# Rebalancing engine work and issue order in the first projection, gates and recurrence phases

A Trainium2 kernel in raw Bass, reviewed for correctness before it was run.

## The reference

~~~python
import math
import jax, jax.numpy as jnp
from jax import lax
import numpy as np
D_MODEL = 1024
BATCH = 1
SEQ = 2048
DEPTH = 1
HEAD_DIM = 64
MIX_WIDTH = D_MODEL
RWKV_WIDTH = MIX_WIDTH // 2
ATTN_WIDTH = MIX_WIDTH - RWKV_WIDTH
RWKV_HEADS = RWKV_WIDTH // HEAD_DIM
ATTN_Q_HEADS = ATTN_WIDTH // HEAD_DIM
ATTN_KV_HEADS = 2
ATTN_GROUP = ATTN_Q_HEADS // ATTN_KV_HEADS
DECAY_LORA = 64
ICLR_LORA = 64
GATE_LORA = 128
N_DIRS = 2
WINDOW = 128
BLOCK = 128
REL_BUCKETS = 32
REL_MAX_DIST = 128
D_FF = ((8 * D_MODEL // 3 + 127) // 128) * 128
CONV_WIDTH = 3
NORM_EPS = 1e-6
LNX_EPS = 64e-5
RWKV_SPLITS = [RWKV_WIDTH, 2 * RWKV_WIDTH, 3 * RWKV_WIDTH,
               3 * RWKV_WIDTH + DECAY_LORA, 3 * RWKV_WIDTH + DECAY_LORA + ICLR_LORA]
RWKV_COLS = 3 * RWKV_WIDTH + DECAY_LORA + ICLR_LORA + GATE_LORA
KV_COLS = ATTN_KV_HEADS * HEAD_DIM
ATTN_COLS = ATTN_WIDTH + 2 * KV_COLS
N_IN = RWKV_COLS + ATTN_COLS
kernel_name = "hybrid_rwkv7_swa_convglu_encoder"
def rms_norm(x, g, eps=NORM_EPS):
    xf = x.astype(jnp.float32)
    y = xf * lax.rsqrt(jnp.mean(xf * xf, axis=-1, keepdims=True) + eps)
    return (y * g.astype(jnp.float32)).astype(x.dtype)
def t5_bucket(rel):
    nb = REL_BUCKETS // 2
    max_exact = nb // 2
    ret = jnp.where(rel > 0, nb, 0)
    n = jnp.abs(rel)
    large = max_exact + (jnp.log(jnp.maximum(n, 1).astype(jnp.float32) / max_exact)
                         / math.log(REL_MAX_DIST / max_exact) * (nb - max_exact)).astype(jnp.int32)
    large = jnp.minimum(large, nb - 1)
    return ret + jnp.where(n < max_exact, n, large)
def rwkv7_step(S, inp):
    r, w, k, v, a, b = inp
    sa = jnp.einsum('dbhvk,dbhk->dbhv', S, a)
    S = S * w[..., None, :] + sa[..., None] * b[..., None, :] + v[..., :, None] * k[..., None, :]
    y = jnp.einsum('dbhvk,dbhk->dbhv', S, r)
    return S, y
def rwkv7_bidir(p, mu_prev, mu_next, w0, w2, a0, a2, g2, k_k, k_a, r_k, lnx_w, lnx_b):
    B, T, _ = p.shape
    H, N, C = RWKV_HEADS, HEAD_DIM, RWKV_WIDTH
    pf = p.astype(jnp.float32)
    prev = jnp.pad(pf, ((0, 0), (1, 0), (0, 0)))[:, :-1]
    nxt = jnp.pad(pf, ((0, 0), (0, 1), (0, 0)))[:, 1:]
    pf = pf + mu_prev * (prev - pf) + mu_next * (nxt - pf)
    r, k, v, xw, xa, xg = jnp.split(pf, RWKV_SPLITS, axis=-1)
    w_raw = w0[:, None, None, :] + jnp.einsum('btr,drc->dbtc', jnp.tanh(xw), w2)
    decay = jnp.exp(-jnp.exp(-jax.nn.softplus(-w_raw) - 0.5))
    iclr = jax.nn.sigmoid(a0[:, None, None, :] + jnp.einsum('btr,drc->dbtc', xa, a2))
    gate = jax.nn.sigmoid(xg) @ g2
    heads = lambda t: t.reshape(t.shape[:-1] + (H, N))
    kk = heads(k * k_k)
    kk = kk * lax.rsqrt(jnp.sum(kk * kk, axis=-1, keepdims=True) + 1e-12)
    kd = k[None] * (1.0 + (iclr - 1.0) * k_a)
    b = heads(iclr) * kk[None]
    def dirs(t):
        t = jnp.stack([t[0], jnp.flip(t[1], axis=1)])
        return jnp.moveaxis(t, 2, 0)
    shared = lambda t: jnp.broadcast_to(t[None], (N_DIRS,) + t.shape)
    xs = (dirs(shared(heads(r))), dirs(heads(decay)), dirs(heads(kd)),
          dirs(shared(heads(v))), dirs(shared(-kk)), dirs(b))
    S0 = jnp.zeros((N_DIRS, B, H, N, N), jnp.float32)
    _, y = lax.scan(rwkv7_step, S0, xs)
    y = jnp.moveaxis(y, 0, 2)
    y = y[0] + jnp.flip(y[1], axis=1)
    mu = jnp.mean(y, axis=-1, keepdims=True)
    var = jnp.mean(jnp.square(y - mu), axis=-1, keepdims=True)
    y = ((y - mu) * lax.rsqrt(var + LNX_EPS)).reshape(B, T, C) * lnx_w + lnx_b
    bonus = jnp.sum(heads(r) * heads(kd[0] + kd[1]) * r_k, axis=-1, keepdims=True) * heads(v)
    return ((y + bonus.reshape(B, T, C)) * gate).astype(p.dtype)
def banded_attention(q, k, v, q_gain, k_gain, rel_bias, sink):
    B, T, _ = q.shape
    nb = T // BLOCK
    q = rms_norm(q.reshape(B, T, ATTN_Q_HEADS, HEAD_DIM), q_gain)
    k = rms_norm(k.reshape(B, T, ATTN_KV_HEADS, HEAD_DIM), k_gain)
    v = v.reshape(B, T, ATTN_KV_HEADS, HEAD_DIM)
    qb = q.reshape(B, nb, BLOCK, ATTN_KV_HEADS, ATTN_GROUP, HEAD_DIM)
    def windows(t):
        tp = jnp.pad(t, ((0, 0), (BLOCK, BLOCK), (0, 0), (0, 0)))
        tp = tp.reshape(B, nb + 2, BLOCK, ATTN_KV_HEADS, HEAD_DIM)
        return jnp.concatenate([tp[:, :-2], tp[:, 1:-1], tp[:, 2:]], axis=2)
    kw, vw = windows(k), windows(v)
    s = jnp.einsum('bnqhgd,bnkhd->bnhgqk', qb, kw).astype(jnp.float32) * (HEAD_DIM ** -0.5)
    q_off = jnp.arange(BLOCK)[:, None]
    k_off = jnp.arange(3 * BLOCK)[None, :] - BLOCK
    rel = k_off - q_off
    bias = rel_bias[t5_bucket(rel)].astype(jnp.float32)
    bias = jnp.transpose(bias, (2, 0, 1)).reshape(ATTN_KV_HEADS, ATTN_GROUP, BLOCK, 3 * BLOCK)
    k_pos = jnp.arange(nb)[:, None] * BLOCK + k_off
    valid = (jnp.abs(rel) <= WINDOW)[None] & ((k_pos >= 0) & (k_pos < T))[:, None, :]
    s = jnp.where(valid[None, :, None, None], s + bias, -jnp.inf)
    sink_l = sink.astype(jnp.float32).reshape(ATTN_KV_HEADS, ATTN_GROUP)[None, None, :, :, None, None]
    m = jnp.maximum(jnp.max(s, axis=-1, keepdims=True), sink_l)
    pr = jnp.exp(s - m)
    denom = jnp.sum(pr, axis=-1, keepdims=True) + jnp.exp(sink_l - m)
    o = jnp.einsum('bnhgqk,bnkhd->bnqhgd', (pr / denom).astype(v.dtype), vw)
    return o.reshape(B, T, ATTN_WIDTH)
def conv_glu(h, w_up, conv_w, conv_b, w_down):
    T = h.shape[1]
    u = h @ w_up
    pad = CONV_WIDTH // 2
    up = jnp.pad(u, ((0, 0), (pad, pad), (0, 0)))
    u = sum(up[:, i:i + T] * conv_w[i] for i in range(CONV_WIDTH)) + conv_b
    g, val = jnp.split(u, 2, axis=-1)
    return (jax.nn.silu(g) * val) @ w_down
def setup_inputs(seed: int = 0) -> dict:
    key = jax.random.key(seed)
    ks = jax.random.split(key, 26)
    L, C = DEPTH, RWKV_WIDTH
    nrm = lambda k, shape, s: jax.random.normal(k, shape, jnp.float32) * s
    return {
        "x": nrm(ks[0], (BATCH, SEQ, D_MODEL), 1.0),
        "g_mix": 1.0 + nrm(ks[1], (L, D_MODEL), 0.02),
        "w_in": nrm(ks[2], (L, D_MODEL, N_IN), D_MODEL ** -0.5),
        "mu_prev": jax.random.uniform(ks[3], (L, RWKV_COLS), jnp.float32, 0.0, 0.5),
        "mu_next": jax.random.uniform(ks[4], (L, RWKV_COLS), jnp.float32, 0.0, 0.5),
        "w0": jax.random.uniform(ks[5], (L, N_DIRS, C), jnp.float32, -6.5, -1.0),
        "w2": nrm(ks[6], (L, N_DIRS, DECAY_LORA, C), 0.1),
        "a0": nrm(ks[7], (L, N_DIRS, C), 0.3),
        "a2": nrm(ks[8], (L, N_DIRS, ICLR_LORA, C), 0.5 * ICLR_LORA ** -0.5),
        "g2": nrm(ks[9], (L, GATE_LORA, C), GATE_LORA ** -0.5),
        "k_k": 0.85 + nrm(ks[10], (L, C), 0.05),
        "k_a": 1.0 + nrm(ks[11], (L, C), 0.05),
        "r_k": nrm(ks[12], (L, RWKV_HEADS, HEAD_DIM), 0.1),
        "lnx_w": 1.0 + nrm(ks[13], (L, C), 0.02),
        "lnx_b": nrm(ks[14], (L, C), 0.01),
        "q_gain": 1.0 + nrm(ks[15], (L, HEAD_DIM), 0.02),
        "k_gain": 1.0 + nrm(ks[16], (L, HEAD_DIM), 0.02),
        "rel_bias": nrm(ks[17], (REL_BUCKETS, ATTN_Q_HEADS), 0.3),
        "sink": nrm(ks[18], (L, ATTN_Q_HEADS), 0.5),
        "w_out": nrm(ks[19], (L, MIX_WIDTH, D_MODEL), MIX_WIDTH ** -0.5),
        "g_ffn": 1.0 + nrm(ks[20], (L, D_MODEL), 0.02),
        "w_up": nrm(ks[21], (L, D_MODEL, 2 * D_FF), D_MODEL ** -0.5),
        "conv_w": nrm(ks[22], (L, CONV_WIDTH, 2 * D_FF), CONV_WIDTH ** -0.5),
        "conv_b": nrm(ks[23], (L, 2 * D_FF), 0.01),
        "w_down": nrm(ks[24], (L, D_FF, D_MODEL), D_FF ** -0.5),
    }
def reference(x, g_mix, w_in, mu_prev, mu_next, w0, w2, a0, a2, g2, k_k, k_a, r_k, lnx_w, lnx_b,
              q_gain, k_gain, rel_bias, sink, w_out, g_ffn, w_up, conv_w, conv_b, w_down):
    for l in range(DEPTH):
        h = rms_norm(x, g_mix[l])
        proj = h @ w_in[l]
        p_rwkv = proj[..., :RWKV_COLS]
        q = proj[..., RWKV_COLS:RWKV_COLS + ATTN_WIDTH]
        k = proj[..., RWKV_COLS + ATTN_WIDTH:RWKV_COLS + ATTN_WIDTH + KV_COLS]
        v = proj[..., RWKV_COLS + ATTN_WIDTH + KV_COLS:]
        y_rwkv = rwkv7_bidir(p_rwkv, mu_prev[l], mu_next[l], w0[l], w2[l], a0[l], a2[l], g2[l],
                             k_k[l], k_a[l], r_k[l], lnx_w[l], lnx_b[l])
        y_attn = banded_attention(q, k, v, q_gain[l], k_gain[l], rel_bias, sink[l])
        x = x + jnp.concatenate([y_rwkv, y_attn], axis=-1) @ w_out[l]
        x = x + conv_glu(rms_norm(x, g_ffn[l]), w_up[l], conv_w[l], conv_b[l], w_down[l])
    return x
_drawn_inputs = setup_inputs
def setup_inputs(seed=0):
    import zlib
    import numpy as np
    out = dict(_drawn_inputs(seed))
    spreads = {}
    factors = {'g_mix': 3.504,
     'w2': 4.276,
     'lnx_w': 28.062,
     'lnx_b': 60.821,
     'q_gain': 8.0,
     'k_gain': 8.0,
     'rel_bias': 7.87,
     'sink': 8.0,
     'g_ffn': 12.647,
     'conv_b': 24.917}
    for name, (base, spread) in spreads.items():
        noise = np.random.default_rng([zlib.crc32(name.encode()), seed]).standard_normal(out[name].shape)
        drawn = base * np.exp(spread * noise) if base else spread * noise
        out[name] = __import__('jax').numpy.asarray(drawn.astype(out[name].dtype))
    for name, factor in factors.items():
        out[name] = (out[name] * factor).astype(out[name].dtype)
    return out
~~~

## The kernel before

This version passed the check below.

Parts that the change does not touch are left out, as marked.

~~~python
from contextlib import ExitStack
import numpy as np
import concourse.bass as bass
from concourse import mybir
ALU = mybir.AluOpType
ACT = mybir.ActivationFunctionType
AX_X = mybir.AxisListType.X
F32 = mybir.dt.float32
F32R = mybir.dt.float32r
P = 128
T = 2048
DM = 1024
KD = DM // P
NT = 512
TN = T // NT
HD = 64
RW = 512
RU = RW // P
R_TILES = 14
AH = 8
L = 64
NCH = T // L
NB = T // P
FT = 22
EPS = 1e-6
LNX_EPS = 64e-5
KAPPA = float(np.exp(-0.5))
NEG = -1e30
CONST_COLS = dict(ident=128, heads_ones=128, all_ones=128)
MASK_COLS = dict(halves=2, both0=128, both1=128, running0=128, running1=128)
# ... lines 31 to 58 left out
def semaphores(nc, ctx, phase, names):
    return {n: ctx.enter_context(nc.semaphore(f"{phase}_{n}")) for n in names}
# ... lines 61 to 71 left out
STEP = 16
BIAS_COPIES = STEP + P // STEP - 1
# ... lines 74 to 84 left out
def first_block(nc, K):
    QK = AH // 2 + 1
    MT = QK + 1
    ITEMS = TN * MT
    AHEAD = (TN - 1) * MT + 1
    BIAS = {AHEAD: range(0, 2), AHEAD + 1: range(2, 5), AHEAD + 2: range(5, 8)}
    SCALE = {3: range(0, 2), 4: range(2, 5), 5: range(5, 8)}
    HIGH = {4: range(0, 4), 5: range(4, 8)}
    with ExitStack() as ctx:
        sb = lambda n, s, t=F32: ctx.enter_context(nc.sbuf_tensor("first_" + n, s, t))
        ps = lambda n, s: ctx.enter_context(nc.psum_tensor("first_" + n, s, F32))
        S = semaphores(nc, ctx, "first", [
# ... lines 97 to 130 left out
        with nc.Block() as block:
            @block.sync
            def _(sp):
                def load_x(n, ks):
                    for k in ks:
                        done(sp, "low", (n - 1) * KD + k + 1)
                        sp.dma_start(xt[:, k], K.d["xT"][:, k, toks(n)]).then_inc(S[f"x_in{k}"], 16)
                def load_w(g):
                    done(sp, "w_lo", g - 1)
                    sp.dma_start(w[:, g % 2], K.d["w_attn"][g % MT]).then_inc(S[f"w_in{g % 2}"], 16)
# ... lines 141 to 144 left out
                sp.dma_start(outside, K.d["outside"]).then_inc(S["rb_in"], 16)
                sp.dma_start(relb[:, :], K.d["rel_bias"]).then_inc(S["rb_in"], 16)
                load_w(0)
                load_w(1)
                load_w(2)
                sp.wait_ge(S["bias_copied"], 1)
                sp.dma_start(K.bias_rows, row.unsqueeze(1).to_broadcast([AH, BIAS_COPIES, 512])).then_inc(
                    S["bias_out"], 16)
                def body(g, n, m):
                    if 2 <= g + 3 < ITEMS:
                        load_w(g + 3)
                    if m == 0 and n + 1 < TN:
                        load_x(n + 1, range(KD))
                    if m >= 1 and is_qk(g - 1) and m - 1 < QK - 1:
                        q = g - 1
                        done(sp, "normed", qk_count(q) + 1)
                        sp.dma_start(K.q_dram[:, m - 1, toks(n)], raw[:, q % 2]).then_inc(
                            S[f"q_saved{q % 2}"], 16)
                    if g in BIAS:
                        done(sp, "low", TN * KD)
                        done(sp, "x_summed", KD + TN - 1)
                        load_bias(K, sp, S["bias_in"], BIAS[g])
                    if g == AHEAD + 2:
# ... lines 168 to 225 left out
            def _(act):
                def squares(n, ks):
                    for k in ks:
                        done(act, f"x_in{k}", 16 * (n + 1))
# ... lines 230 to 234 left out
                        else:
                            done(act, "x_added", (n - 1) * (KD - 1) + max(k - 2, 1))
                        nc.scalar.activation(sq[:, k % 2], xt[:, k], ACT.Square).then_inc(S["x_squared"], 1)
                def root(n):
                    done(act, "x_summed", KD + n)
                    done(act, "scaled", n * KD)
                    nc.scalar.activation(inv[:, :], p_ss[:, :], ACT.Sqrt, scale=1.0 / DM,
                                         bias=K.vec("eps")).then_inc(S["x_rooted"], 1)
                def high(n, ks):
                    for k in ks:
                        done(act, "scaled", n * KD + k + 1)
                        nc.scalar.activation(K.h_hi[:, k, toks(n)], xt[:, k], ACT.Copy,
                                             scale=K.vec("g_mix", k)).then_inc(S["high"], 1)
                def split(g):
                    done(act, f"w_in{g % 2}", 16 * (g // 2 + 1))
                    done(act, "projected", g - 1)
                    nc.scalar.copy(w_hi[:, g % 2], w[:, g % 2]).then_inc(S["w_hi"], 1)
                def head_root(g):
# ... lines 253 to 255 left out
                    nc.scalar.activation(head_inv[:, g % 2], p_heads[:, g % 2], ACT.Sqrt, scale=1.0 / HD,
                                         bias=K.vec("eps")).then_inc(S["rooted"], 1)
                def copy_v(g):
                    n = g // MT
# ... lines 260 to 264 left out
                def take(g):
# ... lines 266 to 271 left out
                    elif g >= 2:
                        done(act, "turned", (g - 2) // MT + 1)
                    nc.scalar.copy(raw[:, g % 2], p_proj[:, g % 2]).then_inc(S["copied"], 1)
                    if is_qk(g):
                        done(act, "summed", qk_count(g) - 1)
                        nc.scalar.activation(head_sq[:, g % 2], p_proj[:, g % 2], ACT.Square).then_inc(
                            S["squared"], 1)
                act.wait_ge(S["const_in"], 32)
                squares(0, range(KD))
                root(0)
                split(0)
                high(0, range(KD))
                def body(g, n, m):
                    if g + 1 < ITEMS:
                        split(g + 1)
                    if n + 1 < TN and m in (1, 2):
                        squares(n + 1, range(4 * (m - 1), 4 * m))
                    if g >= 1:
                        head_root(g - 1) if is_qk(g - 1) else copy_v(g - 1)
                    if n + 1 < TN and m >= 4:
                        high(n + 1, HIGH[m])
                    take(g)
                    if n + 1 < TN and m == 2:
                        root(n + 1)
                slots(act, body)
                copy_v(ITEMS - 1)
            @block.gpsimd
            def _(pool):
                tt = nc.gpsimd.tensor_tensor
                def scale(n, ks):
                    for k in ks:
                        done(pool, "x_inverted", n + 1)
                        tt(xt[:, k], xt[:, k], inv[:, :], ALU.mult).then_inc(S["scaled"], 1)
                def split(g):
                    done(pool, "w_hi", g + 1)
# ... lines 307 to 317 left out
            def _(dve):
                def invert(n):
                    done(dve, "x_rooted", n + 1)
                    nc.vector.reciprocal(inv[:, :], inv[:, :]).then_inc(S["x_inverted"], 1)
                def added(n, ks):
                    for k in ks:
                        if k == 0:
# ... lines 325 to 350 left out
                dve.wait_ge(S["const_in"], 32)
                nc.vector.tensor_scalar(q_gain[:, :], K.vec("q_gain"), -HD ** -0.5, None, ALU.mult).then_inc(
                    S["gained"], 1)
                dve.wait_ge(S["gained"], 1)
                invert(0)
                dve.wait_ge(S["bias_row"], 1)
                nc.vector.tensor_scalar(row, p_row[0:AH, :], -1.0, None, ALU.mult).then_inc(S["bias_copied"], 1)
                low(0, range(KD))
                def body(g, n, m):
                    if n + 1 < TN and m in (1, 2):
                        added(n + 1, range(4 * (m - 1), 4 * m))
                    if n + 1 < TN and m == 3:
                        invert(n + 1)
                    if n + 1 < TN and m >= 4:
                        low(n + 1, HIGH[m])
                    if g >= 1 and is_qk(g - 1):
                        normed(g - 1)
                slots(dve, body)
        end_phase(nc, S)
def end_phase(nc, sems):
    nc.clear_and_free_semaphores(list(sems.values()))
    nc.all_engine_barrier()
def attention_block(nc, K):
    HH = AH // 2
    HW = HH // 2
    W = 3 * P
    ITEMS = NB * AH
    PB = 2 * HH
    GROUPS = ITEMS // HH
    SCALE, TURN, WEIGH = 5, 7, 9
    with ExitStack() as ctx:
        sb = lambda n, s: ctx.enter_context(nc.sbuf_tensor("attention_" + n, s, F32))
        ps = lambda n, s: ctx.enter_context(nc.psum_tensor("attention_" + n, s, F32))
        S = semaphores(nc, ctx, "attention", [
# ... lines 385 to 422 left out
        with nc.Block() as block:
# ... lines 424 to 517 left out
            @block.gpsimd
            def _(pool):
                def scale(i, b, h):
                    if not last_of_group(i):
# ... lines 522 to 524 left out
            def _(dve):
                nc.vector.tensor_scalar(nsink[:, :], K.vec("sink"), -1.0, None, ALU.mult)
                nc.vector.tensor_scalar(s_sb[:, :, W], K.vec("sink"), -1.0, None, ALU.mult).then_inc(
                    S["sink_set"], 1)
                dve.wait_ge(S["sink_set"], 1)
                def score(i, b, h):
# ... lines 531 to 536 left out
                    nc.vector.tensor_tensor_reduce(
                        s_sb[:, h, lo:hi], p_s[:, i % 3, lo:hi], bias[:, h, lo:hi], 1.0, nsink[:, h:h + 1],
                        ALU.add, ALU.min, least[:, b % 2, h:h + 1]).then_inc(S["biased"], 1)
                def invert(i, b, h):
                    if last_of_group(i):
# ... lines 542 to 544 left out
                        if b >= 2:
                            scaled(dve, i - 2 * AH - 1)
                            scaled(dve, i - 2 * AH)
                        nc.vector.reciprocal(halves(inv), halves(den)).then_inc(
                            S["inverted"], 1)
                def copy(i, b, h):
# ... lines 551 to 562 left out
def rwkv_project_block(nc, K):
    RKV = 3 * RU
    with ExitStack() as ctx:
        sb = lambda n, s, t=F32: ctx.enter_context(nc.sbuf_tensor("rwkv_project_" + n, s, t))
        S = semaphores(nc, ctx, "rwkv_project", ["padded", "keep_a", "keep_set", "w_in", "w_hi", "w_lo"]
# ... lines 568 to 578 left out
        p_proj = ctx.enter_context(nc.psum_tensor("p_rwkv", [P, 2, TN, NT], F32))
# ... lines 580 to 582 left out
        with nc.Block() as block:
# ... lines 584 to 657 left out
            def _(dve):
# ... lines 659 to 663 left out
                for b in range(2):
                    nc.vector.memset(raw[:, b, 0:T + 2:T + 1], 0.0).then_inc(S["padded"], 1)
                nc.vector.tensor_scalar(keep[:, :], mu_p, -1.0, 1.0, ALU.mult, ALU.add).then_inc(S["keep_a"], 1)
                dve.wait_ge(S["keep_a"], 1)
# ... lines 668 to 692 left out
                        S[f"mixed2{b}"], 1)
                pairs(dve, tile)
        end_phase(nc, S)
GATES = ("csum0", "b1_0", "kd_0", "kk", "csum1", "b1_1", "kd_1")
GATE = {n: slice(RU * j, RU * j + RU) for j, n in enumerate(GATES)}
def gates_block(nc, K):
    CN = NT // L
    TT = NT // P
    ITEMS = 2 * RU
    RAW_AT = {0: 1, ITEMS + 3: 2, 2 * ITEMS + 3: 3}
    ROOTS_AT = {4: 0, ITEMS + 2: 1, 2 * ITEMS - 1: 2, 3 * ITEMS - 1: 3}
    SUMS_AT = {5: 0, ITEMS + 2: 1, 2 * ITEMS - 1: 2, 3 * ITEMS - 1: 3}
    UNIT_AT = {6: 0, ITEMS + 2: 1, 2 * ITEMS - 1: 2, 3 * ITEMS - 1: 3}
    IRING = 9
    with ExitStack() as ctx:
        sb = lambda n, s: ctx.enter_context(nc.sbuf_tensor("gates_" + n, s, F32))
        ps = lambda n, s: ctx.enter_context(nc.psum_tensor("gates_" + n, s, F32))
        S = semaphores(nc, ctx, "gates", [
            "tok_lora", "iclr_lora", "ss", "csum", "sig", "iclr", "sq", "log", "inv", "row", "kk", "b1",
            "ones", "less", "csum_out", "keep", "kd", "kn", "w_in", "k_in0", "k_in1", "saved0", "saved1"])
        lora = K.lora
        tri = sb("tri", [P, 2, P])
        row = sb("row", [P, T])
# ... lines 716 to 730 left out
        def done(eng, name, n):
            if n > 0:
                eng.wait_ge(S[name], n)
        def out_free(eng, n):
            if n >= 2:
                eng.wait_ge(S[f"saved{n % 2}"], 16 * len(GATES) if n % 2 == 0 else 32)
        with nc.Block() as block:
            @block.sync
            def _(sp):
                src = K.rkv.rearrange("c p m t -> p c (m t)")
                dst = K.gates.rearrange("c p m t -> p c (m t)")
                def load(n):
                    sp.dma_start(keys[:, n % 2].rearrange("p c m t -> p c (m t)"),
                                 src[:, n * CN:(n + 1) * CN, RU * L:2 * RU * L]).then_inc(
                        S[f"k_in{n % 2}"], 16)
                load(0)
                load(1)
                for n in range(TN):
# ... lines 749 to 782 left out
                    save("csum1", "kd_1")
                sp.wait_ge(S["saved0"], 16 * (len(GATES) + 2))
                sp.wait_ge(S["saved1"], 64)
            @block.tensor
            def _(pe):
# ... lines 788 to 793 left out
                def running(g, n, i, d, t):
                    done(pe, "sig", g + 1)
                    done(pe, "csum_out", g - 1)
                    for u in range(RU):
                        mm = pe.matmul(p_csum[:, g % 2, u], sig[:, g % 2, u * P:(u + 1) * P], tri[:, d],
                                       start=True, stop=True)
                    mm.then_inc(S["csum"], 1)
                for g, (n, i, d, j) in enumerate(items):
                    done(pe, "row", n + 1)
# ... lines 803 to 813 left out
                        running(g - 1, *items[g - 1])
                    if g in SUMS_AT:
                        sums(SUMS_AT[g])
                running(len(items) - 1, *items[-1])
            @block.scalar
            def _(act):
                at = columns_at(MASK_COLS)[0]["running0"][0]
                act.dma_start(tri[:, :, :].rearrange("p d t -> p (d t)"),
                              K.d["masks"][:, at:at + 2 * P]).then_inc(S["w_in"], 16)
                def roots(n):
                    for u in range(0, RU, 2):
                        done(act, "ss", n * RU + u + 2)
                        nc.scalar.activation(inv[:, u:u + 2], p_ss[:, :], ACT.Ln, bias=K.vec("tiny")).then_inc(
                            S["log"], 1)
                        done(act, "log", (n * RU + u) // 2 + 1)
                        nc.scalar.activation(inv[:, u:u + 2], inv[:, u:u + 2], ACT.Exp, scale=-0.5).then_inc(
                            S["inv"], 1)
                for g, (n, i, d, j) in enumerate(items):
                    done(act, "tok_lora", g + 1)
                    done(act, "csum", g - 1)
                    nc.scalar.activation(sig[:, g % 2], p_tok[:, g % 2], ACT.Sigmoid).then_inc(S["sig"], 1)
                    done(act, "iclr_lora", g + 1)
                    done(act, "b1", g - IRING + 1)
                    done(act, "keep", g - IRING + 1)
                    nc.scalar.activation(iclr[:, g % IRING], p_iclr[:, g % 2], ACT.Sigmoid,
                                         bias=K.vec("a0", d * RU + j)).then_inc(S["iclr"], 1)
                    if g < TN:
                        nc.scalar.activation(K.xg[:, g * NT:(g + 1) * NT], K.xg[:, g * NT:(g + 1) * NT], ACT.Sigmoid)
                    if g in ROOTS_AT:
                        act.preload_act_table_set("natural_log_exp_and_others")
                        roots(ROOTS_AT[g])
            @block.gpsimd
            def _(pool):
                def raw(n):
                    pool.wait_ge(S[f"k_in{n % 2}"], 16 * (n // 2 + 1))
                    done(pool, "kn", n)
                    for u in range(RU):
                        op = nc.gpsimd.tensor_tensor(
                            by_chunk(kk[:, u]), keys[:, n % 2, :, u, :],
                            K.vec("k_k", u).unsqueeze(2).to_broadcast([P, CN, L]), ALU.mult)
                    op.then_inc(S["kk"], 1)
                    done(pool, "kk", n + 1)
                    nc.gpsimd.tensor_tensor(inv[:, :, :], kk[:, :, :], kk[:, :, :], ALU.mult).then_inc(S["sq"], 1)
                raw(0)
                for g, (n, i, d, u) in enumerate(items):
                    if g in RAW_AT:
                        raw(RAW_AT[g])
                    done(pool, "iclr", g + 1)
                    done(pool, "kn", n + 1)
                    out_free(pool, n)
                    nc.gpsimd.tensor_tensor(out[:, n % 2, :, group(f"b1_{d}") + u, :], by_chunk(iclr[:, g % IRING]),
                                            out[:, n % 2, :, group("kk") + u, :], ALU.mult).then_inc(S["b1"], 1)
            @block.vector
            def _(dve):
                nc.vector.memset(row[64:128, 0:NT], 1.0).then_inc(S["ones"], 1)
                nc.vector.tensor_scalar(less[:, :], K.vec("k_a"), -1.0, 1.0, ALU.mult, ALU.add).then_inc(
                    S["less"], 1)
                def copy_row(n):
                    at = slice(n * NT, (n + 1) * NT)
                    nc.vector.tensor_copy(row[0:64, at], K.xw[0:64, at]).then_inc(S["row"], 1)
                def unit(n):
                    out_free(dve, n)
                    for u in range(RU):
                        done(dve, "inv", (n * RU + u) // 2 + 1)
                        op = nc.vector.tensor_tensor(out[:, n % 2, :, group("kk") + u, :], by_chunk(kk[:, u]),
                                                     by_chunk(inv[:, u]), ALU.mult)
                    op.then_inc(S["kn"], 1)
                def times_k(g, n, i, d, u):
                    done(dve, "keep", g + 1)
                    nc.vector.tensor_tensor(out[:, n % 2, :, group(f"kd_{d}") + u, :],
                                            by_chunk(keep[:, g % 2]), keys[:, n % 2, :, u, :],
                                            ALU.mult).then_inc(S["kd"], 1)
                def sums_out(g, n, i, d, t):
                    done(dve, "csum", g + 1)
                    chunks = P // L
                    nc.vector.tensor_copy(
                        out[:, n % 2, t * chunks:(t + 1) * chunks, GATE[f"csum{d}"], :],
                        p_csum[:, g % 2].rearrange("p u (c t) -> p c u t", t=L)).then_inc(S["csum_out"], 1)
                dve.wait_ge(S["less"], 1)
                copy_row(0)
                for g, (n, i, d, u) in enumerate(items):
                    if g == 1:
                        nc.vector.memset(row[64:128, NT:], 1.0).then_inc(S["ones"], 1)
                        for m in range(1, TN):
                            copy_row(m)
                    if i == 0:
                        dve.wait_ge(S[f"k_in{n % 2}"], 16 * (n // 2 + 1))
                    done(dve, "iclr", g + 1)
                    done(dve, "kd", g - 1)
                    nc.vector.tensor_scalar(keep[:, g % 2], iclr[:, g % IRING], K.vec("k_a", u), less[:, u:u + 1],
                                            ALU.mult, ALU.add).then_inc(S["keep"], 1)
                    times_k(g, n, i, d, u)
                    sums_out(g, n, i, d, u)
                    if g in UNIT_AT:
                        unit(UNIT_AT[g])
        end_phase(nc, S)
def recurrence_block(nc, K):
    LAG = 8
    RING = LAG + 1
    GROUP = 4
    NG = NCH // GROUP
    BL = 32
    PARTS = (0.31, 0.62, 0.93, 1.0)
    SLOTS = range(-LAG - 1, NCH)
    live = lambda c: 0 <= c < NCH
    TURNS = 3
    turns = lambda c: range(max(0, (c + LAG) * TURNS), min(NCH // 2, (c + LAG + 1) * TURNS))
    with ExitStack() as ctx:
        def sb(n, *s):
            return [ctx.enter_context(nc.sbuf_tensor(f"rec_{n}{d}", [P, *s], F32)) for d in range(2)]
        def one(n, *s):
            return ctx.enter_context(nc.sbuf_tensor("rec_" + n, [P, *s], F32))
        S = {}
        for n in ("in_even", "in_odd", "v_even", "v_odd", "y_even", "y_odd", "raw_even", "raw_odd", "kept_even",
                  "kept_odd",
                  "dec", "grow", "g_copied", "x_copied", "u_copied", "m_copied", "tok_copied", "v_copied", "y_copied",
                  "spread", "ar", "diag_a", "diag_b", "ak_masked", "rb_masked", "h_added", "h_decayed",
                  "merged", "b", "k", "gram", "cross", "corner", "x", "u", "h", "ak", "rb", "tok_b", "tok", "y", "v"):
            S[n] = [ctx.enter_context(nc.semaphore(f"rec_{n}{d}")) for d in range(2)]
        G = {n: ctx.enter_context(nc.semaphore("rec_" + n)) for n in
             ("init", "dec_set", "mask_in", "turned", "solved", "returned", "step", "eye_zero", "eye_set", "first_quarter_in")}
        INIT = 6 + 2 * 4
# ... lines 936 to 950 left out
        H = sb("H", 2, RU, L)
        ys = sb("ys", 2, RU, L)
        Z = sb("Z", RU, L)
        side = sb("side", RU, L)
        low = sb("low", RU, L)
        E = one("E", 2 * GROUP * RU, BL)
        W = one("W", BL, BL)
        V = one("V", BL, BL)
# ... lines 959 to 964 left out
        bank = [[ctx.enter_context(nc.psum_tensor(f"rec_bank{j}{d}", [P, RU, P], F32)) for j in range(4)]
# ... lines 966 to 968 left out
        GROUPS = (("csum", "b1", "kd", "kk"), ("kk", "csum", "b1", "kd"))
        FIRST = (0, 3)
# ... lines 971 to 975 left out
        HALVES = [slice(0, 64), slice(64, 128)]
        DIRS = range(2)
# ... lines 978 to 985 left out
        def solve(eng, ops, g, i):
# ... lines 987 to 995 left out
            for b in range(BL - 1):
# ... lines 997 to 1002 left out
                ops.tensor_tensor(product, W[:, below, b].unsqueeze(2).to_broadcast([P, n, b + 1]),
                   V[:, b, cols].unsqueeze(1).to_broadcast([P, n, b + 1]), ALU.mult).then_inc(
                    G["step"], 1)
                done_all(eng, "step", steps + 1)
                op = ops.tensor_tensor(V[:, below, cols], V[:, below, cols], product, ALU.add)
                op.then_inc(G["step"], 1)
        with nc.Block() as block:
            @block.sync
            def _(sp):
# ... lines 1012 to 1045 left out
                def first_quarter():
                    chunks = slice(0, NCH // TN)
                    for j in range(2):
                        sp.dma_start(K.rv[:, j].rearrange("p c m t -> p c (m t)"),
                                     rkv_dram[:, chunks, 2 * j * RU * L:(2 * j + 1) * RU * L]).then_inc(
                            G["first_quarter_in"], 16)
                    for d in DIRS:
# ... lines 1053 to 1055 left out
                        sp.dma_start(mix_keys(K, d).rearrange("p c m t -> p c (m t)"),
                                     gat_dram[:, chunks, cols.start * L:cols.stop * L]).then_inc(
                            G["first_quarter_in"], 16)
                load(0)
# ... lines 1060 to 1063 left out
                for c in SLOTS:
# ... lines 1065 to 1069 left out
                    if c == -1:
                        for d in DIRS:
                            for n in ("kept_even", "kept_odd"):
                                sp.wait_ge(S[n][d], 16 * (NCH // 4))
                        load_v(0)
                        load_v(1)
# ... lines 1076 to 1081 left out
                for d in DIRS:
                    for n in ("y_even", "y_odd"):
                        sp.wait_ge(S[n][d], 16 * (NCH // 2))
                sp.wait_ge(G["first_quarter_in"], 64)
            @block.tensor
# ... lines 1087 to 1279 left out
            @block.gpsimd
            def _(pool):
                tt = nc.gpsimd.tensor_tensor
                def keys(f, d):
                    done(pool, "grow", d, f + 1)
                    done(pool, "y", d, f - RING + 1)
                    tt(bt[d][:, f % RING], given(d, f, "b1"), grow[d][:, :, :], ALU.mult).then_inc(S["b"][d], 1)
                    tt(kt[d][:, f % RING], given(d, f, "kd"), grow[d][:, :, :], ALU.mult).then_inc(S["k"][d], 1)
                for d in DIRS:
                    nc.gpsimd.memset(ring_g[d][:, :, :, 0:BL], 0.0).then_inc(G["init"], 1)
                    nc.gpsimd.memset(low[d][:, :, :], 0.0).then_inc(G["init"], 1)
                    nc.gpsimd.memset(side[d][:, :, :], 0.0).then_inc(G["init"], 1)
                for c in SLOTS:
                    f = c + LAG
# ... lines 1294 to 1299 left out
            def _(dve):
                tt = nc.vector.tensor_tensor
                half = lambda j: mask_of("halves")[:, j:j + 1]
                STEPS = 2 * (BL - 1)
# ... lines 1304 to 1341 left out
                def state_decay(c, d):
# ... lines 1343 to 1345 left out
                    new = H[d][:, (c + 1) % 2]
                    tt(new, new, dec_end[d][:, c].unsqueeze(2).to_broadcast([P, RU, L]), ALU.mult).then_inc(
                        S["h_decayed"][d], 1)
                def diagonal_a(f, d):
# ... lines 1350 to 1402 left out
def mix_block(nc, K):
    CN = NT // L
    EARLY = 6
    LATE = 2
    SLOTS = TN * KD
    with ExitStack() as ctx:
        sb = lambda n, s, t=F32: ctx.enter_context(nc.sbuf_tensor("mix_" + n, s, t))
        ps = lambda n, s: ctx.enter_context(nc.psum_tensor("mix_" + n, s, F32))
        S = semaphores(nc, ctx, "mix", [
# ... lines 1412 to 1436 left out
        ORDER = list(range(RU, KD)) + list(range(RU))
# ... lines 1438 to 1441 left out
        AHEAD = (TN - 1) * KD + 1
        HALF = KD // 2
# ... lines 1444 to 1448 left out
        LATEST = SLOTS - 2
# ... lines 1450 to 1461 left out
        with nc.Block() as block:
            @block.sync
            def _(sp):
                def load_w(m):
                    done(sp, "w_lo", m - 1)
                    sp.dma_start(w[:, m % 2], K.d["w_out"][m]).then_inc(S[f"w_in{m % 2}"], 16)
# ... lines 1468 to 1478 left out
                def load_keys(n, at, rkv, gat):
                    done(sp, "dot", n * RU)
                    for d in range(2):
                        cols = GATE[f"kd_{d}"]
                        sp.dma_start(flat(key[d]), gat[:, at, cols.start * L:cols.stop * L]).then_inc(
                            S["k_in"], 16)
                    sp.dma_start(flat(rv[:, 0]), rkv[:, at, 0:RU * L]).then_inc(S["k_in"], 16)
                    done(sp, "with_bonus", n * RU)
                    sp.dma_start(flat(rv[:, 1]), rkv[:, at, 2 * RU * L:3 * RU * L]).then_inc(S["v_in"], 16)
# ... lines 1488 to 1523 left out
                for b in range(3):
                    sp.wait_ge(S[f"saved{b}"], 16 * len(range(b, SLOTS, 3)))
            @block.tensor
            def _(pe):
                ones = K.const("heads_ones")
                def mean(g, n, u):
                    done(pe, "both", g + 1)
                    done(pe, "centred", g)
                    pe.matmul(by_chunk(p_mean[:, :]), ones, y[:, 0, :, u], start=True, stop=True).then_inc(
                        S["mean"], 1)
                def sums(g, n, u):
                    done(pe, "squared", g + 1)
                    done(pe, "log", g)
                    pe.matmul(p_var[:, :], ones, sq[:, g % 2], start=True, stop=True).then_inc(
                        S["square_mean"], 1)
                    done(pe, "key1", g + 1)
                    done(pe, "bonus", g)
                    pe.matmul(by_chunk(p_dot[:, :]), ones, key[0][:, :, u], start=True, stop=True).then_inc(
                        S["dot"], 1)
                    if g == 0:
# ... lines 1544 to 1588 left out
            def _(act):
# ... lines 1590 to 1604 left out
                def square(g, n, u):
                    done(act, "centred", g + 1)
                    done(act, "norm0", g - 1)
                    nc.scalar.activation(by_chunk(sq[:, g % 2]), y[:, 0, :, u], ACT.Square).then_inc(
                        S["squared"], 1)
                def root(g, n, u):
                    done(act, "square_mean", g + 1)
                    nc.scalar.activation(sq[:, g % 2], p_var[:, :], ACT.Ln, scale=1.0 / HD,
                                         bias=K.vec("ln_eps")).then_inc(S["log"], 1)
                    done(act, "log", g + 1)
                    nc.scalar.activation(sq[:, g % 2], sq[:, g % 2], ACT.Exp, scale=-0.5).then_inc(S["inv"], 1)
                def square_x(s):
                    done(act, "added", s + 1)
                    done(act, "gathered", gathers(s - 1) if (s - 2) % KD == 0 else gathers(s - 2))
                    nc.scalar.activation(x_sq[:, s % 2], xt[:, s % 3], ACT.Square).then_inc(S["x_squared"], 1)
                def total_root(n):
                    done(act, "total", n + 1)
                    nc.scalar.activation(K.inv[n][:, :], p_total[:, :], ACT.Sqrt, scale=1.0 / DM,
                                         bias=K.vec("eps")).then_inc(S["total_root"], 1)
                def part_high(i, name):
                    for c, at in enumerate(chunks):
# ... lines 1626 to 1652 left out
            @block.gpsimd
            def _(pool):
                tt = nc.gpsimd.tensor_tensor
                def sums(g, n, u):
# ... lines 1657 to 1675 left out
            def _(dve):
# ... lines 1677 to 1697 left out
                def gated(g, n, u):
                    done(dve, "dot", g + 1)
                    done(dve, "v_in", 16 * n)
                    tt(rv[:, 1, :, u], by_chunk(p_dot[:, :]), rv[:, 1, :, u], ALU.mult).then_inc(S["bonus"], 1)
                    done(dve, "inv", g + 1)
                    stt(out=y[:, 0, :, u], in0=y[:, 0, :, u], scalar=K.vec("lnx_w", u),
                        in1=by_chunk(sq[:, g % 2]), op0=ALU.mult, op1=ALU.mult).then_inc(S["norm0"], 1)
                    done(dve, "norm0", g + 1)
                    done(dve, "bonus", g + 1)
# ... lines 1707 to 1709 left out
                    done(dve, "gate", g + 1)
                    tt(y[:, 0, :, u], y[:, 0, :, u], by_chunk(p_gate[:, :]), ALU.mult).then_inc(S["gated"], 1)
                def add_x(s):
                    n, m = s // KD, s % KD
# ... lines 1714 to 1717 left out
                    done(dve, f"x_in{s % 3}", 16 * (s // 3 + 1))
                    tt(xt[:, s % 3], p_out[:, s % 3], xt[:, s % 3], ALU.add).then_inc(S["added"], 1)
                def scale(i):
                    done(dve, f"x{i // KD}_in", 32)
# ... lines 1722 to 1745 left out
                def invert(n):
                    done(dve, "total_root", n + 1)
                    nc.vector.reciprocal(K.inv[n][:, :], K.inv[n][:, :]).then_inc(S["total_inv"], 1)
                for s in slots:
                    for i in weight_ahead(s, 1):
# ... lines 1751 to 1782 left out
UP_PARTS = range(1, 8)
UP_X, UP_Y, UP_Z = (0, 5), (2, 6), 4
def up_operand(K, i):
    return K.a_hi[i], K.a_lo[i], K.b_hi[i], K.b_lo[i]
def up_block(nc, K):
    G = 2 * FT
    HALF = KD // 2
    with ExitStack() as ctx:
        S = semaphores(nc, ctx, "up", [f"p{i}" for i in UP_PARTS] + [f"a_hi{i}" for i in UP_PARTS]
# ... lines 1792 to 1799 left out
        A = {"11": a_raw[:, 0, 0:HALF], "12": a_raw[:, 0, HALF:], "21": a_raw[:, 1, 0:HALF],
# ... lines 1801 to 1812 left out
        LAST = FT - 1
# ... lines 1814 to 1825 left out
        with nc.Block() as block:
# ... lines 1827 to 1901 left out
            def _(act):
# ... lines 1903 to 1949 left out
                def c12(g):
                    done(act, "p3", g + 1)
                    done(act, "gated", g)
                    done(act, "kept", g)
                    copy(raw[:, 0, T1], bank(UP_X[g % 2])).then_inc(S["c12"], 1)
                def tap0(half, g):
                    c = "gv"[half]
# ... lines 1957 to 1968 left out
                def sigmoid(g):
                    done(act, "tap2_g", g + 1)
                    done(act, "kept", g + 1)
                    nc.scalar.activation(raw[:, 0, cols(g)], con[:, 0, 0:count(g)], ACT.Sigmoid).then_inc(S["sig"], 1)
                for g in range(-1, G + 1):
                    here_now = live(g)
# ... lines 1975 to 2014 left out
            @block.gpsimd
            def _(pool):
                nc.gpsimd.memset(raw[:, :, 1:2 + 2 * NT + 1:2 * NT + 1], 0.0).then_inc(S["padded"], 1)
                for g in range(G):
# ... lines 2019 to 2196 left out
def down_block(nc, K):
    HK = FT // 2
    HM = KD // 2
    ORDER = (1, 2, 7, 6, 5, 3, 4)
    PASS = len(ORDER) * HK
    STEPS = 2 * PASS
    KEEP = 4
    RING = HK - KEEP
    LAG, LAG4 = 2, 5
    with ExitStack() as ctx:
        sb = lambda n, s, t=F32: ctx.enter_context(nc.sbuf_tensor("down_" + n, s, t))
        S = semaphores(nc, ctx, "down", [f"in{i}_{k}" for i in (1, 2, 7, 6) for k in range(HK)]
# ... lines 2209 to 2217 left out
        p_x, p_y = (ctx.enter_context(nc.psum_tensor("down_p_" + n, [P, HM, NT], F32)) for n in "xy")
# ... lines 2219 to 2455 left out
VECS = dict(eps=1, g_mix=KD, g_ffn=KD, mu_prev=R_TILES, mu_next=R_TILES, q_gain=1, k_gain=1, k_k=RU, k_a=RU,
            r_k=RU, lnx_w=RU, lnx_b=RU, w0=2 * RU, a0=2 * RU, sink=AH, tiny=1, ln_eps=1,
            conv_w=3 * 2 * FT, conv_b=2 * FT)
def build(nc, d, out):
    K = Kit()
# ... lines 2461 to 2466 left out
    K.bias_rows = nc.dram_tensor("bias_rows", [AH, BIAS_COPIES, 512], F32, kind=d["_scratch"]).ap()
    K.rkv = nc.dram_tensor("rkv_chunks", [NCH, P, 3 * RU, L], F32, kind=d["_scratch"]).ap()
    K.gates = nc.dram_tensor("gate_chunks", [NCH, P, len(GATES) * RU, L], F32, kind=d["_scratch"]).ap()
    K.q_dram = nc.dram_tensor("q_dram", [P, AH // 2, T], F32, kind=d["_scratch"]).ap()
    K.v_chunks = nc.dram_tensor("v_chunks", [NCH, P, RU * L], F32, kind=d["_scratch"]).ap()
    K.attn_out = nc.dram_tensor("attn_out", [P, RU, T], F32, kind=d["_scratch"]).ap()
    K.y_dirs = nc.dram_tensor("y_dirs", [2, NCH, P, RU * L], F32, kind=d["_scratch"]).ap()
    K.x2_dram = nc.dram_tensor("x2_dram", [KD, P, T], F32, kind=d["_scratch"]).ap()
    K.act_out = nc.dram_tensor("act_out", [FT, P, T], F32, kind=d["_scratch"]).ap()
    with ExitStack() as ctx:
        K.early = ExitStack()
        K.vecs = ctx.enter_context(nc.sbuf_tensor("vecs_sb", [P, nvec], F32))
        K.consts = K.early.enter_context(nc.sbuf_tensor("consts_sb", [P, ncst], F32))
# ... lines 2480 to 2483 left out
def phases(nc, K):
    hold = lambda n, s, t=F32, side="left": nc.sbuf_tensor(n, s, t, side=side)
# ... lines 2486 to 2527 left out
    with ExitStack() as up:
# ... lines 2529 to 2538 left out
        K.up_p = up.enter_context(nc.psum_tensor("up_p", [P, 8, NT], F32))
# ... lines 2540 to 2543 left out
def kernel(**inputs):
# ... lines 2545 to 2589 left out
    for name, a in laid.items():
        a = _np.ascontiguousarray(a)
        arrays[f"in_{name}"] = a
        d[name] = nc.dram_tensor(f"in_{name}", a.shape, _mybir.dt.from_np(a.dtype), kind="ExternalInput").ap()
    out = nc.dram_tensor("out_dram", (KD, 128, T), _mybir.dt.float32, kind="ExternalOutput").ap()
# ... lines 2595 to 2598 left out
~~~

## The change

The change moves work between engines and earlier in the schedule to shorten three phases. In the gates block, gpsimd drops out: VectorE forms the scaled keys and the `b1` products, while ScalarE takes the squares and evacuates the running sums from PSUM. A computed table, `B1_AT`, spreads the `b1` products after each `unit`. The first block loads the next x tile ahead of a weight tile and squares all eight slices in one slot, and the recurrence replaces a fixed three turns per slot with a gradual table.

~~~diff
--- before.py
+++ after.py
@@ -150,12 +150,12 @@
                 sp.wait_ge(S["bias_copied"], 1)
                 sp.dma_start(K.bias_rows, row.unsqueeze(1).to_broadcast([AH, BIAS_COPIES, 512])).then_inc(
                     S["bias_out"], 16)
                 def body(g, n, m):
-                    if 2 <= g + 3 < ITEMS:
-                        load_w(g + 3)
                     if m == 0 and n + 1 < TN:
                         load_x(n + 1, range(KD))
+                    if g + 3 < ITEMS:
+                        load_w(g + 3)
                     if m >= 1 and is_qk(g - 1) and m - 1 < QK - 1:
                         q = g - 1
                         done(sp, "normed", qk_count(q) + 1)
                         sp.dma_start(K.q_dram[:, m - 1, toks(n)], raw[:, q % 2]).then_inc(
@@ -283,10 +283,10 @@
                 high(0, range(KD))
                 def body(g, n, m):
                     if g + 1 < ITEMS:
                         split(g + 1)
-                    if n + 1 < TN and m in (1, 2):
-                        squares(n + 1, range(4 * (m - 1), 4 * m))
+                    if n + 1 < TN and m == 1:
+                        squares(n + 1, range(KD))
                     if g >= 1:
                         head_root(g - 1) if is_qk(g - 1) else copy_v(g - 1)
                     if n + 1 < TN and m >= 4:
                         high(n + 1, HIGH[m])
@@ -356,10 +356,10 @@
                 dve.wait_ge(S["bias_row"], 1)
                 nc.vector.tensor_scalar(row, p_row[0:AH, :], -1.0, None, ALU.mult).then_inc(S["bias_copied"], 1)
                 low(0, range(KD))
                 def body(g, n, m):
-                    if n + 1 < TN and m in (1, 2):
-                        added(n + 1, range(4 * (m - 1), 4 * m))
+                    if n + 1 < TN and m == 1:
+                        added(n + 1, range(KD))
                     if n + 1 < TN and m == 3:
                         invert(n + 1)
                     if n + 1 < TN and m >= 4:
                         low(n + 1, HIGH[m])
@@ -698,12 +698,17 @@
 def gates_block(nc, K):
     CN = NT // L
     TT = NT // P
     ITEMS = 2 * RU
-    RAW_AT = {0: 1, ITEMS + 3: 2, 2 * ITEMS + 3: 3}
     ROOTS_AT = {4: 0, ITEMS + 2: 1, 2 * ITEMS - 1: 2, 3 * ITEMS - 1: 3}
     SUMS_AT = {5: 0, ITEMS + 2: 1, 2 * ITEMS - 1: 2, 3 * ITEMS - 1: 3}
     UNIT_AT = {6: 0, ITEMS + 2: 1, 2 * ITEMS - 1: 2, 3 * ITEMS - 1: 3}
+    SQUARES_AT = {1: 0, ITEMS + 1: 1, 2 * ITEMS - 2: 2, 3 * ITEMS - 2: 3}
+    RAW_AT = {ITEMS - 1: 1, 2 * ITEMS - 3: 2, 3 * ITEMS - 3: 3}
+    unit_at = {n: g for g, n in UNIT_AT.items()}
+    B1_AT = {}
+    for b in range(TN * ITEMS):
+        B1_AT.setdefault(max(b, unit_at[b // ITEMS] + b % ITEMS // 2), []).append(b)
     IRING = 9
     with ExitStack() as ctx:
         sb = lambda n, s: ctx.enter_context(nc.sbuf_tensor("gates_" + n, s, F32))
         ps = lambda n, s: ctx.enter_context(nc.psum_tensor("gates_" + n, s, F32))
@@ -819,8 +824,19 @@
             def _(act):
                 at = columns_at(MASK_COLS)[0]["running0"][0]
                 act.dma_start(tri[:, :, :].rearrange("p d t -> p (d t)"),
                               K.d["masks"][:, at:at + 2 * P]).then_inc(S["w_in"], 16)
+                def squares(n):
+                    done(act, "kk", n + 1)
+                    done(act, "kn", n)
+                    nc.scalar.activation(inv[:, :, :], kk[:, :, :], ACT.Square).then_inc(S["sq"], 1)
+                def sums_out(g, n, i, d, t):
+                    done(act, "csum", g + 1)
+                    chunks = P // L
+                    out_free(act, n)
+                    nc.scalar.copy(
+                        out[:, n % 2, t * chunks:(t + 1) * chunks, GATE[f"csum{d}"], :],
+                        p_csum[:, g % 2].rearrange("p u (c t) -> p c u t", t=L)).then_inc(S["csum_out"], 1)
                 def roots(n):
                     for u in range(0, RU, 2):
                         done(act, "ss", n * RU + u + 2)
                         nc.scalar.activation(inv[:, u:u + 2], p_ss[:, :], ACT.Ln, bias=K.vec("tiny")).then_inc(
@@ -830,45 +846,38 @@
                             S["inv"], 1)
                 for g, (n, i, d, j) in enumerate(items):
                     done(act, "tok_lora", g + 1)
                     done(act, "csum", g - 1)
+                    if g in SQUARES_AT:
+                        squares(SQUARES_AT[g])
                     nc.scalar.activation(sig[:, g % 2], p_tok[:, g % 2], ACT.Sigmoid).then_inc(S["sig"], 1)
                     done(act, "iclr_lora", g + 1)
                     done(act, "b1", g - IRING + 1)
                     done(act, "keep", g - IRING + 1)
                     nc.scalar.activation(iclr[:, g % IRING], p_iclr[:, g % 2], ACT.Sigmoid,
                                          bias=K.vec("a0", d * RU + j)).then_inc(S["iclr"], 1)
+                    if g >= 1:
+                        sums_out(g - 1, *items[g - 1])
                     if g < TN:
                         nc.scalar.activation(K.xg[:, g * NT:(g + 1) * NT], K.xg[:, g * NT:(g + 1) * NT], ACT.Sigmoid)
                     if g in ROOTS_AT:
                         act.preload_act_table_set("natural_log_exp_and_others")
                         roots(ROOTS_AT[g])
-            @block.gpsimd
-            def _(pool):
-                def raw(n):
-                    pool.wait_ge(S[f"k_in{n % 2}"], 16 * (n // 2 + 1))
-                    done(pool, "kn", n)
-                    for u in range(RU):
-                        op = nc.gpsimd.tensor_tensor(
-                            by_chunk(kk[:, u]), keys[:, n % 2, :, u, :],
-                            K.vec("k_k", u).unsqueeze(2).to_broadcast([P, CN, L]), ALU.mult)
-                    op.then_inc(S["kk"], 1)
-                    done(pool, "kk", n + 1)
-                    nc.gpsimd.tensor_tensor(inv[:, :, :], kk[:, :, :], kk[:, :, :], ALU.mult).then_inc(S["sq"], 1)
-                raw(0)
-                for g, (n, i, d, u) in enumerate(items):
-                    if g in RAW_AT:
-                        raw(RAW_AT[g])
-                    done(pool, "iclr", g + 1)
-                    done(pool, "kn", n + 1)
-                    out_free(pool, n)
-                    nc.gpsimd.tensor_tensor(out[:, n % 2, :, group(f"b1_{d}") + u, :], by_chunk(iclr[:, g % IRING]),
-                                            out[:, n % 2, :, group("kk") + u, :], ALU.mult).then_inc(S["b1"], 1)
+                sums_out(len(items) - 1, *items[-1])
             @block.vector
             def _(dve):
                 nc.vector.memset(row[64:128, 0:NT], 1.0).then_inc(S["ones"], 1)
                 nc.vector.tensor_scalar(less[:, :], K.vec("k_a"), -1.0, 1.0, ALU.mult, ALU.add).then_inc(
                     S["less"], 1)
+                def raw(n):
+                    dve.wait_ge(S[f"k_in{n % 2}"], 16 * (n // 2 + 1))
+                    for u in range(RU):
+                        op = nc.vector.tensor_scalar(by_chunk(kk[:, u]), keys[:, n % 2, :, u, :], K.vec("k_k", u),
+                                                     None, ALU.mult)
+                    op.then_inc(S["kk"], 1)
+                def times_kk(g, n, i, d, u):
+                    nc.vector.tensor_tensor(out[:, n % 2, :, group(f"b1_{d}") + u, :], by_chunk(iclr[:, g % IRING]),
+                                            out[:, n % 2, :, group("kk") + u, :], ALU.mult).then_inc(S["b1"], 1)
                 def copy_row(n):
                     at = slice(n * NT, (n + 1) * NT)
                     nc.vector.tensor_copy(row[0:64, at], K.xw[0:64, at]).then_inc(S["row"], 1)
                 def unit(n):
@@ -882,16 +891,11 @@
                     done(dve, "keep", g + 1)
                     nc.vector.tensor_tensor(out[:, n % 2, :, group(f"kd_{d}") + u, :],
                                             by_chunk(keep[:, g % 2]), keys[:, n % 2, :, u, :],
                                             ALU.mult).then_inc(S["kd"], 1)
-                def sums_out(g, n, i, d, t):
-                    done(dve, "csum", g + 1)
-                    chunks = P // L
-                    nc.vector.tensor_copy(
-                        out[:, n % 2, t * chunks:(t + 1) * chunks, GATE[f"csum{d}"], :],
-                        p_csum[:, g % 2].rearrange("p u (c t) -> p c u t", t=L)).then_inc(S["csum_out"], 1)
                 dve.wait_ge(S["less"], 1)
                 copy_row(0)
+                raw(0)
                 for g, (n, i, d, u) in enumerate(items):
                     if g == 1:
                         nc.vector.memset(row[64:128, NT:], 1.0).then_inc(S["ones"], 1)
                         for m in range(1, TN):
@@ -902,11 +906,15 @@
                     done(dve, "kd", g - 1)
                     nc.vector.tensor_scalar(keep[:, g % 2], iclr[:, g % IRING], K.vec("k_a", u), less[:, u:u + 1],
                                             ALU.mult, ALU.add).then_inc(S["keep"], 1)
                     times_k(g, n, i, d, u)
-                    sums_out(g, n, i, d, u)
                     if g in UNIT_AT:
                         unit(UNIT_AT[g])
+                    for b in B1_AT.get(g, ()):
+                        done(dve, "kn", items[b][0] + 1)
+                        times_kk(b, *items[b])
+                    if g in RAW_AT:
+                        raw(RAW_AT[g])
         end_phase(nc, S)
 def recurrence_block(nc, K):
     LAG = 8
     RING = LAG + 1
@@ -915,10 +923,10 @@
     BL = 32
     PARTS = (0.31, 0.62, 0.93, 1.0)
     SLOTS = range(-LAG - 1, NCH)
     live = lambda c: 0 <= c < NCH
-    TURNS = 3
-    turns = lambda c: range(max(0, (c + LAG) * TURNS), min(NCH // 2, (c + LAG + 1) * TURNS))
+    TURNED_BY = (0, 1, 2, 4, 6, 10, 14, NCH // 2)
+    turns = lambda c: range(TURNED_BY[c + LAG], TURNED_BY[c + LAG + 1]) if 0 <= c + LAG < len(TURNED_BY) - 1 else ()
     with ExitStack() as ctx:
         def sb(n, *s):
             return [ctx.enter_context(nc.sbuf_tensor(f"rec_{n}{d}", [P, *s], F32)) for d in range(2)]
         def one(n, *s):
~~~

## The check

The check is the build for the chip, then a run in the instruction-level simulator with its race detector on. The run must end, and the outputs must be finite and agree with the reference within bounds. The ways it can end:

A. it passes
B. a data race: two accesses to the same memory (SBUF, PSUM or DRAM) that nothing orders, a PSUM bank conflict among them
C. a semaphore race: a wait that different increments can meet, or an increment or clear that is not ordered with a wait and can change what the wait sees
D. deadlock or hang: instructions wait on each other for ever, whether the build finds the cycle, the simulator stops, or the run times out
E. NaN or inf turns up in an output or on the way
F. wrong values: finite, but they differ from the reference by more than the check allows
G. a read of memory that was never written or still holds another tile's data, or an access out of bounds
H. the build refuses the kernel: no space, an operand or instruction that the hardware rules do not allow, or a check of the builder such as low-precision accumulation
I. the chip stops the program with an error

## The review, before the run

The gates block carries most of the risk, because four jobs change engine while the SP, which saves `out` and reloads `keys`, is untouched.

**`b1` schedule.** `unit_at` is {0:6, 1:10, 2:15, 3:23}. `B1_AT` becomes 6:[0,1], 7:[2,3], 8:[4,5], 9:[6,7], 10:[8,9], 11:[10,11], then one item per slot from 12 to 31. All 32 items appear once and in ascending order, so a `b1` count still names the item it used to. Each item runs no earlier than its own slot, so `done(dve, "iclr", g + 1)` covers its `iclr` read.

**`iclr` ring of 9.** ScalarE at g waits for `b1` ≥ g-8. Item 0 is done in DVE slot 6 and is needed at g=9. No item runs more than six slots late, so the ring cannot lock.

**`kk`.** `raw(1)`, `raw(2)` and `raw(3)` run at the ends of slots 7, 13 and 21, after `unit(0)`, `unit(1)` and `unit(2)` at 6, 10 and 15. Between each pair, `done(dve, "kn", items[b][0] + 1)` waits for that unit, so even the same-engine reuse has a semaphore. ScalarE's read in `squares` is finished because `unit` waited on `inv`, which follows `ss` and `sq`.

**`inv`.** `squares(n)` waits for `kk` ≥ n+1 and `kn` ≥ n. It runs at g=1, 9, 14, 22, before `sums` at PE slots 5, 10, 15, 23. The roots overwrite `inv` only after `ss`.

**`p_csum` and ScalarE/PE cycles.**
- ScalarE at g runs `sums_out(g-1)`, which needs `running(g-1)` in PE iteration g.
- That matmul needs `sig(g-1)` and `csum_out` ≥ g-2, both finished by ScalarE slot g-1.
- At g=4, `sig(4)` precedes `roots(0)`, and `sums_out(2)` already gave `csum_out` ≥ 3 in slot 3, so PE iteration 5 reaches `sums(0)`.
- The trailing `sums_out(31)` meets the trailing `running`.
- Each p_csum half is 4×128 fp32, one bank, and it is read only after its `csum`.

**`out` reuse.** ScalarE calls `out_free(act, n)`. `times_k` has no such wait, but `unit(2)` at 15 and `unit(3)` at 23 wait before items 16 and 24. `saved0` ≥ 112 needs n=0's `b1` (DVE slot 9) and sums (ScalarE slot 8). `saved1` ≥ 32 needs `b1` of item 15 and `csum_out` 16. Neither depends on the waiting instruction.

**Least trusted: the hidden SP waits in gates.** Previously `csum_out` followed `times_k` on VectorE, so it also implied that the `kd` store was done. On ScalarE it no longer does. If a save of `kd` or a reload of `keys` leaned on that, it would now race. A separate `kd` semaphore makes an explicit wait likely, and `b1` now implies `kd`. `load(2)` cannot sit behind n=1's `b1_0` save, since the old `raw(2)` ran before item 11.

**First block.** The dropped lower bound was always true. At m=0, `load_x(n+1)` waits for `low(n)`, issued by DVE before its loop for n = 0 and otherwise finished in its previous m=5 slot, which needs no weight tile beyond those already issued. Squares and adds both move to m=1. The two-deep `sq` ring still alternates through `x_squared` and `x_added`, and both loops precede `head_root` and `normed`. Root at m=2 and invert at m=3 remain later.

**Recurrence.** The table covers 0..15 exactly once in f=0..6, and `()` elsewhere is iterable. The last turn falls at c=-2, before the SP's `kept` wait at c=-1. Three turns per slot already exceeded a two-deep even/odd ring, so four should add no new kind of wait. The bodies that use `turns` are hidden, including any save one slot late.

**Operands and numerics.** The ScalarE copy has three free dimensions, and the `tensor_scalar` takes a [P,1] scalar as neighbouring code does. Copy on fp32 gives the same values as before, and Square should to within rounding. `TURNS` is removed; the visible code has no other use.

A 0.74, B 0.10, C 0.03, D 0.07, E 0.01, F 0.02, G 0.01, H 0.02, I 0.00

Forecast: A.

## The result

The version passed the check. It also gave the right result on a Trainium2 chip.

## Which parts matter

Each of these was run through the same check:

- the change without its part at lines 886 to 920 (from `def sums_out(g, n, i, d, t):`) of the kernel before: deadlocked ("DeadlockException: Deadlock detected! / simulate(): machine quiescent with 29 timeline(s) still parked — deadlock: /   core 0 I-5846: parked on SemWait { wait: SyncWait { sync_type: semaphore, id: 114, ant_name: Some("gates_csum_out"), wait_mode: sem_ge_imm, wait_value: Some(4), wait_reg: None }, receive_overhead_ns: 0 }")

## Why

The riskiest move takes all gpsimd work out of the gates block. Its three products (`kk`, its squares and `b1`) must then be made elsewhere, in an order that ScalarE, TensorE and VectorE can all follow.

**The part-run.** The run without the part at lines 886 to 920 keeps the gpsimd block deleted. VectorE there has neither `raw(0)` nor the `B1_AT` loop and the `RAW_AT` branch, so nothing increments `kk` or `b1`.

In ScalarE's trip g = 1 the code order is the `tok_lora` wait, then `squares(0)`, then `sig`, then `iclr`. `squares(0)` opens with `done(act, "kk", n + 1)`, a wait for 1. Its producer, `raw(0)`, belongs before VectorE's loop and is absent. By the code ScalarE stops there, `sig` and `iclr` stay at 1, and VectorE stops at g = 1 on `done(dve, "iclr", g + 1)`.

The retained VectorE `sums_out` can then raise `csum_out` only to 1, since ScalarE's own `sums_out(0)` stands behind `squares(0)`. The message shows a wait on `gates_csum_out` for 4. It is unlikely to be TensorE: `running` for item 5 asks for that value only after `done(pe, "sig", g + 1)`, a wait for 6. An SP save is the likely waiter, but the message names no engine. The wait is a symptom; the missing `kk` is the root by the code.

**`kk` against `squares`.** `raw(1)`, `raw(2)` and `raw(3)` end VectorE trips 7, 13 and 21. ScalarE asks for them in trips 9, 14 and 22, ahead of its own `iclr` in those trips. VectorE trip 13 needs `iclr` ≥ 14, which ScalarE issues in trip 13, so no cycle forms. The margin for tiles 2 and 3 is one trip. Had `raw(2)` been placed in trip 14, VectorE would first wait for `iclr` ≥ 15, which stands behind ScalarE's wait for `kk` ≥ 3: a deadlock (not run).

**`kk` and `inv` reuse.** Each later `raw` follows `done(dve, "kn", items[b][0] + 1)`, so the last unit has read `kk`. That unit waited on `inv`, so the squares had read it too. `squares(n)` waits for `kn` ≥ n before it overwrites `inv`.

**`iclr` ring.** Item 0's `b1` runs in VectorE trip 6, after `unit(0)`. That trip needs `iclr` ≥ 7. With `IRING = 9`, ScalarE first needs `b1` ≥ 1 in trip 9. With a ring of 6 it would need it in trip 6, before the `iclr` that VectorE awaits, and would deadlock (not run).

**`p_csum`.** TensorE reuses a half only after `done(pe, "csum_out", g - 1)`, that is, after item g − 2 was copied out. ScalarE reads only after `done(act, "csum", g + 1)`. The two halves are separate banks. With one count less, the matmul would still follow that copy through its `sig` wait, since ScalarE issues item g's `sig` after the copy (not run).

**`out`.** ScalarE calls `out_free(act, n)`. VectorE's `unit(2)` and `unit(3)` wait in trips 15 and 23, before items 16 and 24.

**First block.** `load_x(n + 1)` waits for `low(n)`, issued by VectorE before its loop for n = 0 and otherwise in the preceding m = 4 and m = 5 trips, which need no weight newer than those already requested. All eight squares and seven adds of each tile after the first now run at m = 1, on ScalarE and VectorE.

**Recurrence.** `TURNED_BY` covers turns 0 to 15 once, ending at c = −2, before the SP's `kept` wait at c = −1.

**Not settled.** The part-run reverts the recurrence table along with the VectorE lines and stops in gates. It tests neither that table nor the first-block reorder alone. The full pass covers both only together. Whether the SP's saves ever relied on `csum_out` arriving after `kd` is not printed; that they are safe without it rests on that pass.

## On a chip

This version also gave the right result on a Trainium2 chip, so correctness was seen there once. The PSUM page says that two engines on one bank and quadrant raise an error without stalling. By the code the `csum` and `csum_out` waits keep ScalarE and TensorE apart in `p_csum` whatever the timing; whether the rebalancing is faster on the chip is nothing shown.

## The review in hindsight

The forecast was right. It rested on expanding `B1_AT` into trips, checking that "No item runs more than six slots late", and walking the ScalarE and TensorE cycle around `sums_out(g-1)`. The concern it trusted least, `csum_out` no longer implying `kd`, did not show in the full run.

One step was thin. For `squares(n)` the review lists the waits and the trips "g=1, 9, 14, 22", then compares them only with TensorE's `sums`. It does not set them against the VectorE trips 7, 13 and 21 in which `raw` produces `kk`, nor note that ScalarE's `iclr` stands behind `squares` in the same trip. That comparison checks a tight cross-engine dependence, with a margin of one trip for tiles 2 and 3. The part-run stops, by the code, for lack of the same `kk`. Both tables are printed in the change, so the comparison could have been made by reading.

## What to carry to other kernels

When work moves between in-order engines, write out the trip in which each value is produced and the trip in which it is awaited, and note what stands behind that wait in the waiting engine's stream. Treat the removal of the old producer and the arrival of the new one as one change: here the half without the new VectorE producers deadlocked. The semaphore named in a deadlock message may be far downstream, so follow the chain back to a count that nothing raises or to a cycle of waits.
